# A change to a kernel

A Trainium2 kernel in raw Bass. Each change is traced through the code before it is run; then its result is given, and at the end why.

## The inputs

From the reference program:

~~~python
D_MODEL = 2048
BATCH = 1
SEQ = 256
DEPTH = 1
DEC_BATCH = 1
DEC_SEQ = 64
PAST_LEN = 128
CHUNK = 64
WINDOW = 128
WIN_CHUNKS = WINDOW // CHUNK
HEAD_DIM = 64
ATTN_WIDTH = D_MODEL // 2
N_Q_HEADS = ATTN_WIDTH // HEAD_DIM
N_KV_HEADS = N_Q_HEADS // 4
GQA_GROUP = N_Q_HEADS // N_KV_HEADS
KV_WIDTH = N_KV_HEADS * HEAD_DIM
POOL_WINDOWS = (2, 4, 8, 16)
N_POOL_GROUPS = len(POOL_WINDOWS)
POOL_WIDTH = D_MODEL - ATTN_WIDTH
POOL_GROUP_WIDTH = POOL_WIDTH // N_POOL_GROUPS
POOL_HIST = max(POOL_WINDOWS) - 1
D_FF = 4 * D_MODEL
PLE_DIM = 256
IN_WIDTH = ATTN_WIDTH + 2 * KV_WIDTH + POOL_WIDTH + 2 * D_MODEL
NORM_EPS = 1e-6
MASK_VALUE = -1e30
kernel_name = "chunk_causal_swa_sink_pool_hybrid_step"
_drawn_inputs = setup_inputs
def setup_inputs(seed: int = 0) -> dict:
    key = jax.random.key(seed)
    ks = jax.random.split(key, 24)
    nrm = lambda k, shape, s=1.0: (jax.random.normal(k, shape, jnp.float32) * s)
    gain = lambda k, shape: 1.0 + 0.1 * jax.random.normal(k, shape, jnp.float32)
    return {
        'x_prompt': nrm(ks[0], (BATCH, SEQ, D_MODEL)),
        'x_sample': nrm(ks[1], (DEC_BATCH, DEC_SEQ, D_MODEL)),
        'cache_k': nrm(ks[2], (DEPTH, DEC_BATCH, WINDOW, N_KV_HEADS, HEAD_DIM)),
        'cache_v': nrm(ks[3], (DEPTH, DEC_BATCH, WINDOW, N_KV_HEADS, HEAD_DIM)),
        'state_pool': nrm(ks[4], (DEPTH, DEC_BATCH, POOL_HIST, POOL_WIDTH)),
        'p_prompt': nrm(ks[5], (DEPTH, BATCH, SEQ, PLE_DIM)),
        'p_sample': nrm(ks[6], (DEPTH, DEC_BATCH, DEC_SEQ, PLE_DIM)),
        'g_mix': gain(ks[7], (DEPTH, D_MODEL)),
        'w_in': nrm(ks[8], (DEPTH, D_MODEL, IN_WIDTH), D_MODEL ** -0.5),
        'attn_sinks': nrm(ks[9], (DEPTH, N_Q_HEADS), 0.5),
        'w_branch_a': nrm(ks[10], (DEPTH, ATTN_WIDTH, D_MODEL), ATTN_WIDTH ** -0.5),
        'pool_group_w': nrm(ks[11], (DEPTH, N_POOL_GROUPS, POOL_GROUP_WIDTH, POOL_GROUP_WIDTH), POOL_GROUP_WIDTH ** -0.5),
        'pool_scale': gain(ks[12], (DEPTH, POOL_WIDTH)),
        'w_branch_b': nrm(ks[13], (DEPTH, POOL_WIDTH, D_MODEL), POOL_WIDTH ** -0.5),
        'w_out': nrm(ks[14], (DEPTH, D_MODEL, D_MODEL), D_MODEL ** -0.5),
        'g_mlp': gain(ks[15], (DEPTH, D_MODEL)),
        'w_up': nrm(ks[16], (DEPTH, D_MODEL, D_FF), D_MODEL ** -0.5),
        'w_down': nrm(ks[17], (DEPTH, D_FF, D_MODEL), D_FF ** -0.5),
        'g_ple': gain(ks[18], (DEPTH, D_MODEL)),
        'w_ple_gate': nrm(ks[19], (DEPTH, D_MODEL, D_MODEL), D_MODEL ** -0.5),
        'w_ple_proj': nrm(ks[20], (DEPTH, PLE_DIM, D_MODEL), PLE_DIM ** -0.5),
        'g_ple_post': gain(ks[21], (DEPTH, D_MODEL)),
        'g_final': gain(ks[22], (D_MODEL,)),
    }
def setup_inputs(seed=0):
    import zlib
    import numpy as np
    out = dict(_drawn_inputs(seed))
    spreads = {}
    factors = {'attn_sinks': 8.0, 'g_ple': 4.642}
    for name, (base, spread) in spreads.items():
        noise = np.random.default_rng([zlib.crc32(name.encode()), seed]).standard_normal(out[name].shape)
        drawn = base * np.exp(spread * noise) if base else spread * noise
        out[name] = __import__('jax').numpy.asarray(drawn.astype(out[name].dtype))
    for name, factor in factors.items():
        out[name] = (out[name] * factor).astype(out[name].dtype)
    return out
~~~

## The kernel

This version passes the check below. Parts that the changes do not touch are left out, as marked.

~~~python
from contextlib import ExitStack, contextmanager
import concourse.bass as bass
from concourse import mybir
ALU = mybir.AluOpType
ACT = mybir.ActivationFunctionType
AX = mybir.AxisListType
F32 = mybir.dt.float32
F32R = mybir.dt.float32r
P = 128
D = 2048
SEQ, DEC = 256, 64
T = DEC + SEQ
CHUNK = 64
HD = 64
NH, NKV = 16, 4
FF = 4 * D
PLE = 256
POOL_W = (16, 8, 4, 2)
HIST = max(POOL_W) - 1
EPS = 1e-6
MASK = -1e30
KD = D // P
KA = KD // 2
KP = PLE // P
NPAIR = NKV * HD // P
QPP = KA // NPAIR
FB = 4
KF = FF // P // FB
TILES = 16
UNIT = TILES * P
HALF = UNIT // 2
RAW = 4
SPLIT = 4
BANKS = 4
AHEAD = 2
SPLIT_AFTER = (6, 12)
U_KV = 0
U_Q = U_KV + 2 * NPAIR
U_U = U_Q + KA
U_POOL = U_U + KA
U_MIX = U_POOL + 1
MIX = 6
U_OUT = U_MIX + KA * MIX
U_P0 = U_OUT + KD
U_MLP = U_P0 + 1
U_P1 = U_MLP + (FB - 1) * 2 * KF
U_LAST = U_P1 + 1
U_GATE = U_LAST + 2 * KF
UNITS = U_GATE + KD
C_U = U_U
C_POOL = U_POOL
C_MIX = C_POOL + KA
C_OUT = C_MIX + KA * 8
C_P0 = C_OUT + KD
C_MLP = C_P0 + KD // 2
C_P1 = C_MLP + (FB - 1) * 2 * KF
C_LAST = C_P1 + KD // 2
C_GATE = C_LAST + 2 * KF
assert RAW == 4 and not any(c % BANKS for c in (C_U, C_POOL, C_MIX, C_OUT, C_P0, C_MLP, C_P1, C_LAST, C_GATE))
KX = 3 * CHUNK + SEQ
NB = T // CHUNK
KEYS = 2 * CHUNK
def window(b):
    return 0 if b == 0 else CHUNK * (b + 1)
PL = 2 * HIST + T
PL_S, PL_P = HIST, 2 * HIST + DEC
GROUPS = [(b, p) for p in range(NPAIR) for b in range(NB)]
NG = len(GROUPS)
STEPS = NG + 3
U_STEP = U_Q + QPP
assert U_STEP + STEPS - 1 == U_POOL
DOUBLINGS = [POOL_W[c * P * len(POOL_W) // (KA * P)].bit_length() - 1 for c in range(KA)]
DOUBLED = [sum(DOUBLINGS[:c + 1]) for c in range(KA)]
@contextmanager
def fours(eng, first, end):
    with eng.Fori(0, (end - first) // 4, 1) as k:
        yield k * 4 + first
LAST_BLOCKS = (0, P, T - P)
LAST_NEW = (0, P, 2 * P)
NL = len(LAST_BLOCKS)
Y_PARTS = ((0, 2), (2, 6), (6, 11), (11, KD))
def small_ready(eng, used, full, u, n, o):
    if o % 4 == 3:
        eng.wait_ge(used, 2 * u + o // 4 + 1)
    else:
        eng.wait_ge(full, 6 * n + 3 * (o // 4) + o % 4 + 1)
def encoder_step(nc, x, cache_k, cache_v, hist, p_in, weights, gains, post_scale, sinks, alibi,
                 inv_count, ident_in, y, kv_prompt, kv_sample, pool_out):
    ctx = ExitStack()
    with ctx:
        def sb(name, cols, dt=F32, on=ctx):
            return on.enter_context(nc.sbuf_tensor(name, [P, cols], dt))
        def psum(name):
            return ctx.enter_context(nc.psum_tensor(name, [P, 512], F32))
        def sem(name):
            return ctx.enter_context(nc.semaphore(name))
# ... lines 97 to 101 left out
        kx = h[:, KA * T:KA * T + NPAIR * KX]
# ... lines 103 to 105 left out
            vt = sb("vt", NB * NPAIR * P, F32, early)
            bias = sb("bias", KA * KEYS, F32, early)
            prob = sb("prob", 3 * QPP * KEYS, F32, early)
            prob_t = sb("prob_t", 2 * QPP * P, F32, early)
            odd_sum = prob_t[:, 0:T]
            mx, neg, rs, es, rec = (sb(n, NG * QPP, F32, early) for n in ("mx", "neg", "rs", "es", "rec"))
        xb_hi, xb_lo = sb("xb_hi", KD * T, F32R), sb("xb_lo", KD * T, F32R)
        with ExitStack() as early:
            a_hi, a_lo = sb("a_hi", KA * T, F32R, early), sb("a_lo", KA * T, F32R, early)
            with ExitStack() as earlier:
                q = sb("q", 2 * KA * T, F32, earlier)
            b_hi, b_lo = sb("b_hi", KA * T, F32R, early), sb("b_lo", KA * T, F32R, early)
        e = sb("e", KD * T)
        p_raw = sb("p_raw", KP * T)
        p_hi, p_lo = sb("p_hi", KP * T, F32R), sb("p_lo", KP * T, F32R)
        e_sq = sb("e_sq", T)
        diag = sb("diag", NL * P)
        last_var, last_r = sb("last_var", NL), sb("last_r", NL)
        sb("unused", 4 * KA * T - KD * T - 3 * KP * T - T - NL * (P + 2))
        with ExitStack() as early:
# ... lines 126 to 128 left out
            icnt = sb("icnt", len(POOL_W) * HIST, F32, early)
            hst = sb("hst", KA * HIST, F32, early)
# ... lines 131 to 133 left out
        re = sb("re", T)
        tv = sb("tv", 2 * T)
        sq = sb("sq", 2 * T)
        sumsq, esum = sb("sumsq", T), sb("esum", T)
        r = sb("r", T)
        ones, ident = sb("ones", P), sb("ident", P)
        g_all = sb("g_all", 5 * KD)
        G_MIX, G_MLP, G_PLE, G_POST, G_FIN = range(5)
        pscale = sb("pscale", KA)
        sink = sb("sink", KA)
        def gain(g, c):
            return g_all[:, bass.ds(g * KD + c, 1)]
        def tt(c):
            return bass.ds(c * T, T)
        def duo(t, parity):
            return t[:, parity * T:(parity + 1) * T]
        def x_square(c):
            return duo(tv if c & 2 else sq, c % 2)
        acc = [psum(f"acc{i}") for i in range(BANKS)]
        s_ps, t_ps, o_ps, m_ps = psum("s_ps"), psum("t_ps"), psum("o_ps"), psum("m_ps")
        sums = (m_ps, s_ps)
        raw_in = [sem(f"raw_in{i}") for i in range(RAW)]
        hi_done = sem("hi_done")
        lo_done = sem("lo_done")
        used = sem("used")
        full = sem("full")
        taken = sem("taken")
        first_in = [sem(f"first_in{u}") for u in range(AHEAD)]
        x_in = [sem(f"x_in{i}") for i in range(4)]
        gains_in, const_in = sem("gains_in"), sem("const_in")
# ... lines 164 to 169 left out
        xh, xl = sem("xh"), sem("xl")
        xs = sem("xs")
        xadd, xodd = sem("xadd"), sem("xodd")
        n_mm = sem("n_mm")
        n_var = sem("n_var")
        n_first = sem("n_first")
        n_std = sem("n_std")
        n_r = sem("n_r")
        v_tr, v_copy = sem("v_tr"), sem("v_copy")
        q_zero = sem("q_zero")
        line_a = sem("line_a")
        line_s = sem("line_s")
        dbl = sem("dbl")
        p_d = sem("p_d")
        ph, pl = sem("ph"), sem("pl")
        bh = sem("bh")
        at_qk = sem("at_qk")
        at_s = sem("at_s")
        at_c = sem("at_c")
# ... lines 189 to 201 left out
        zero = sem("zero")
        eh, el = sem("eh"), sem("el")
        e_s, e_add = sem("e_s"), sem("e_add")
        uh, ul = sem("uh"), sem("ul")
        gs = sem("gs")
        gv = sem("gv")
        diag_done = sem("diag_done")
        spread = sem("spread")
        yv = sem("yv")
        CONSTS = 16 * 6
        block = ctx.enter_context(nc.Block())
        @block.sync
        def _(sp):
            def load(u, slot):
                nc.sync.dma_start(raw[:, slot * UNIT:(slot + 1) * UNIT],
                                  weights[bass.ds(u * P, P), :]).then_inc(raw_in[slot], 16)
            def load_half(u, half, done):
                cols = half * HALF
                nc.sync.dma_start(raw[:, u * UNIT + cols:u * UNIT + cols + HALF],
                                  weights[u * P:(u + 1) * P, cols:cols + HALF]).then_inc(done, 16)
            def load_x(i):
                part = slice(i * 4 * T, (i + 1) * 4 * T)
                nc.sync.dma_start(h[:, part], x[:, part]).then_inc(x_in[i], 16)
            nc.sync.dma_start(g_all[:, :], gains).then_inc(gains_in, 16)
            load_half(0, 0, first_in[0])
            load_x(0)
            load_x(1)
            load_half(0, 1, raw_in[0])
            load_x(2)
            load_x(3)
            load_half(1, 0, first_in[1])
            load_half(1, 1, raw_in[1])
            load(2, 2)
            for dst, src in ((pscale, post_scale), (sink, sinks), (icnt, inv_count), (ident, ident_in),
                             (hst, hist), (bias, alibi)):
                nc.sync.dma_start(dst[:, :], src).then_inc(const_in, 16)
            load(3, 3)
            with fours(sp, RAW, UNITS - UNITS % RAW) as u:
                for s in range(RAW):
                    sp.wait_ge(lo_done, 2 * u + (2 * s - 2 * RAW + 2))
                    load(u + s, s)
            for u in range(UNITS - UNITS % RAW, UNITS):
                sp.wait_ge(lo_done, 2 * (u - RAW) + 2)
                load(u, u % RAW)
        @block.gpsimd
        def _(pool):
            nc.gpsimd.memset(odd_sum, 0.0).then_inc(xodd, 1)
            for n in range(KD // 2):
                pool.wait_ge(xs, 2 * n + 2)
                pool.wait_ge(xodd, n + 1)
                nc.gpsimd.tensor_tensor(odd_sum, odd_sum, x_square(2 * n + 1), ALU.add).then_inc(xodd, 1)
            nc.gpsimd.memset(q[:, :], 0.0).then_inc(q_zero, 1)
            def probabilities(g):
                pool.wait_ge(at_r, g + 1)
                pg = prob[:, (g % 3) * QPP * KEYS:(g % 3 + 1) * QPP * KEYS].rearrange("p (c k) -> p c k", c=QPP)
                of = rec[:, g * QPP:(g + 1) * QPP].unsqueeze(2).broadcast_to([P, QPP, KEYS])
                nc.gpsimd.tensor_tensor(pg, pg, of, ALU.mult).then_inc(at_p, 1)
            for g in range(U_U - U_STEP - 1):
                probabilities(g)
            n = 0
            for c in range(KA):
                src = pline[:, (c % 2) * PL:(c % 2 + 1) * PL]
                pool.wait_ge(line_a, c + 1)
                pool.wait_ge(taken, C_U + c + 1)
                for k in range(DOUBLINGS[c]):
                    s = 1 << k
                    if k == 0 and c >= 2:
                        pool.wait_ge(p_d, 2 * c - 2)
                    if k == 1 and c:
                        pool.wait_ge(p_d, 2 * c)
                    dst = pacc[:, (n % 2) * PL:(n % 2 + 1) * PL]
                    if n:
                        pool.wait_ge(dbl, n)
                    nc.gpsimd.tensor_tensor(dst[:, 2 * s - 1:PL], src[:, 2 * s - 1:PL], src[:, s - 1:PL - s],
                                            ALU.add).then_inc(dbl, 1)
                    n += 1
                    src = dst
                if U_U - U_STEP - 1 + c < NG:
                    probabilities(U_U - U_STEP - 1 + c)
            for c in range(KD):
                pool.wait_ge(taken, (C_P0 if c < KD // 2 else C_P1 - KD // 2) + c + 1)
                if c:
                    pool.wait_ge(e_add, c)
                nc.gpsimd.tensor_tensor(e_sq[:, :], e[:, tt(c)], e[:, tt(c)], ALU.mult).then_inc(e_s, 1)
                pool.wait_ge(e_s, c + 1)
                nc.gpsimd.tensor_tensor(esum[:, :], esum[:, :], e_sq[:, :], ALU.add).then_inc(e_add, 1)
        @block.tensor
        def _(pe):
            def unit(u, parity, chunk, bank, depth, x_hi, x_lo, moving=None, ready=None, inner=False):
                for t in range(TILES):
                    o, k = divmod(t, depth)
                    half = t // 8
                    if t % 8 == 0:
                        pe.wait_ge(lo_done, 2 * u + (half + 1))
                    if k == 0 and not (isinstance(chunk, int) and chunk + o < BANKS):
                        pe.wait_ge(taken, chunk + (o - BANKS + 1))
                    if ready:
                        ready(o, k)
                    at = (2 * parity + half) * HALF + (t % 8) * P
                    out = acc[(bank + o) % BANKS][:, 0:T]
                    m = moving(o, k) if moving else k
                    nc.tensor.matmul(out, w_hi[:, at:at + P], x_hi[:, m * T:(m + 1) * T], start=k == 0, stop=False)
                    nc.tensor.matmul(out, w_hi[:, at:at + P], x_lo[:, m * T:(m + 1) * T], start=False, stop=False)
                    mm = nc.tensor.matmul(out, w_lo[:, at:at + P], x_hi[:, m * T:(m + 1) * T],
                                          start=False, stop=k == depth - 1)
                    if t % 8 == 7:
                        mm.then_inc(used, 1)
                    elif inner and k == depth - 1:
                        mm.then_inc(full, 1)
            def partition_sum(n, *sources):
                if n >= 2:
                    pe.wait_ge(n_var, n - 1)
                for i, src in enumerate(sources):
                    mm = nc.tensor.matmul(sums[n % 2][:, 0:T], ones[:, :], src,
                                          start=i == 0, stop=i == len(sources) - 1)
                mm.then_inc(n_mm, 1)
            def step(i):
                if 0 <= i - 3 < NG:
                    g = i - 3
                    b, p = GROUPS[g]
                    pe.wait_ge(at_tc, g + 1)
                    if g:
                        pe.wait_ge(at_l, g)
                    src = prob_t[:, (g % 2) * QPP * P:(g % 2 + 1) * QPP * P].rearrange(
                        "k (c s t) -> k c s t", c=QPP, s=2)
                    for side in range(2):
                        at = (b * NPAIR + p) * P + side * HD
                        out = o_ps[side * HD:(side + 1) * HD, 0:QPP * CHUNK].rearrange("d (c t) -> d c t", c=QPP)
                        mm = nc.tensor.matmul(out, vt[:, at:at + HD], src[:, :, side, :], start=True, stop=True)
                    mm.then_inc(at_o, 1)
                if 0 <= i - 2 < NG:
                    g = i - 2
                    pe.wait_ge(at_p, g + 1)
                    if g:
                        pe.wait_ge(at_tc, g)
                    for c in range(QPP):
                        at = ((g % 3) * QPP + c) * KEYS
                        mm = nc.tensor.transpose(t_ps[:, c * P:(c + 1) * P], prob[:, at:at + KEYS], ident[:, :])
                    mm.then_inc(at_t, 1)
                if i < NG:
                    b, p = GROUPS[i]
                    if i:
                        pe.wait_ge(at_s, i)
                    else:
                        pe.wait_ge(v_copy, 3)
                    if b == 0:
                        pe.wait_ge(taken, U_Q + (p + 1) * QPP)
                    kc = p * KX + window(b)
                    for c in range(QPP):
                        qc = ((p * QPP + c) * NB + b) * P
                        mm = nc.tensor.matmul(s_ps[:, c * KEYS:(c + 1) * KEYS], q[:, qc:qc + P],
                                              kx[:, kc:kc + KEYS], start=True, stop=True)
                    mm.then_inc(at_qk, 1)
            for u in range(U_KV, U_STEP):
                unit(u, u % 2, u, u % BANKS, KD, xa_hi, xa_lo,
                     ready=(lambda o, k: pe.wait_ge(xl, k + 1)) if u == 0 else None)
                if u == 2:
                    pe.wait_ge(xadd, KD // 2)
                    pe.wait_ge(xodd, KD // 2 + 1)
                    partition_sum(0, sumsq[:, :], odd_sum)
            pe.wait_ge(taken, U_Q)
            pe.wait_ge(kv_cache, 32)
            pe.wait_ge(const_in, CONSTS)
            for n in range(NB * NPAIR):
                b, p = divmod(n, NPAIR)
# ... lines 367 to 369 left out
                if n % 4 == 3 or n == NB * NPAIR - 1:
                    mm.then_inc(v_tr, 1)
            for u in range(U_STEP, U_POOL):
                unit(u, u % 2, u, u % BANKS, KD, xa_hi, xa_lo)
                step(u - U_STEP)
            unit(U_POOL, U_POOL % 2, C_POOL, 0, 2, d_hi, d_lo, moving=lambda o, k: o // 2 * 2 + k,
                 ready=lambda o, k: pe.wait_ge(pl, o // 2 * 2 + k + 1), inner=True)
            step(STEPS - 1)
            with pe.Fori(0, KA // 2, 1) as j:
# ... lines 379 to 389 left out
            def embed(u, chunk):
                unit(u, u % 2, chunk, 0, KP, p_hi, p_lo, moving=lambda o, k: k,
                     ready=lambda o, k: pe.wait_ge(el, k + 1), inner=True)
            embed(U_P0, C_P0)
            pe.wait_ge(fa, 2 + KD)
            partition_sum(1, sumsq[:, :])
            def up_down(u0, c0, n, at, between=None):
                with fours(pe, 0, KF) as i:
                    for s in range(4):
                        unit(i + u0 + s, (at + s) % 2, i + c0 + s, s, KD, xa_hi, xa_lo,
                             ready=(lambda o, k: pe.wait_ge(fl, k + 1)) if s == 0 else None)
                if between:
                    between()
                with fours(pe, 0, KF) as i:
                    for s in range(4):
                        unit(i + u0 + (KF + s), (at + s) % 2, i + c0 + (KF + s), s, KF, xb_hi, xb_lo,
                             ready=(lambda o, k: pe.wait_ge(ul, n + (2 + k + 1))) if s == 0 else None)
# ... lines 407 to 409 left out
            def embedding_sum():
                pe.wait_ge(e_add, KD)
                partition_sum(2, esum[:, :])
            up_down(U_LAST, C_LAST, (FB - 1) * KF, U_LAST, embedding_sum)
            def gate(u, s, ready=None):
                unit(u + s, (U_GATE + s) % 2, u + (s + C_GATE - U_GATE), s, KD, xa_hi, xa_lo, ready=ready)
# ... lines 416 to 424 left out
            for i, at in enumerate(LAST_BLOCKS):
                mm = nc.tensor.matmul(m_ps[:, i:i + 1], sumsq[:, at:at + P], ones[:, 0:1], start=True, stop=True)
            mm.then_inc(n_mm, 1)
            pe.wait_ge(fs, 3 * KD)
            for i, at in enumerate(LAST_BLOCKS):
                last = (KD - 1) % 2 * T + at
                mm = nc.tensor.matmul(t_ps[:, i:i + 1], sq[:, last:last + P], ones[:, 0:1], start=True, stop=True)
            mm.then_inc(n_mm, 1)
            for i, at in enumerate(LAST_BLOCKS):
                pe.wait_ge(diag_done, i + 1)
# ... lines 435 to 454 left out
            def rounds(u, at):
                return 4 * u + (16 - 4 * (at % RAW))
            def ahead(u, at, halves=range(2)):
                split(u + AHEAD, at + AHEAD, halves)
            def root(n, var, out, cols=T):
                act.wait_ge(n_var, n + 1)
                nc.scalar.activation(out[:, 0:cols], var[:, 0:cols], ACT.Sqrt).then_inc(n_std, 1)
# ... lines 462 to 496 left out
            def step(i):
                if 0 <= i - 3 < NG:
                    g = i - 3
                    b, p = GROUPS[g]
                    act.wait_ge(at_o, g + 1)
                    dst = a_hi[:, :].rearrange("p (c t) -> p c t", c=KA)[:, p * QPP:(p + 1) * QPP,
                                                                         b * CHUNK:(b + 1) * CHUNK]
                    nc.scalar.activation(dst, o_ps[:, 0:QPP * CHUNK].rearrange("p (c t) -> p c t", c=QPP),
                                         ACT.Copy).then_inc(at_h, 1)
                if 0 <= i - 2 < NG:
                    g = i - 2
                    act.wait_ge(at_t, g + 1)
                    if g >= 2:
                        act.wait_ge(at_o, g - 1)
                    nc.scalar.activation(prob_t[:, (g % 2) * QPP * P:(g % 2 + 1) * QPP * P], t_ps[:, :],
                                         ACT.Copy).then_inc(at_tc, 1)
                if i < NG:
                    act.wait_ge(at_m, i + 1)
                    for c in range(QPP):
                        at = ((i % 3) * QPP + c) * KEYS
                        n = i * QPP + c
                        nc.scalar.activation(prob[:, at:at + KEYS], prob[:, at:at + KEYS], ACT.Exp,
                                             bias=neg[:, n:n + 1], accum_out=rs[:, n:n + 1])
                    mine = slice(i * QPP, (i + 1) * QPP)
                    nc.scalar.activation(es[:, mine], es[:, mine], ACT.Exp).then_inc(at_e, 1)
            def pool_high(c):
                act.wait_ge(p_d, 2 * c + 2)
                nc.scalar.activation(d_hi[:, tt(c)], duo(tv, c % 2), ACT.Copy).then_inc(ph, 1)
# ... lines 525 to 571 left out
            def finish(n, c, g, high, parity):
                square(n, parity)
                nc.scalar.activation(high[:, tt(c)], duo(tv, parity), ACT.Copy, scale=gain(g, c)).then_inc(fh, 1)
                nc.scalar.activation(h[:, tt(c)], duo(tv, parity), ACT.Copy).then_inc(hc, 1)
            def square(n, parity):
                act.wait_ge(fa, n + 1)
                nc.scalar.activation(duo(sq, parity), duo(tv, parity), ACT.Square).then_inc(fs, 1)
            def out_chunks(first, end):
                with fours(act, first, end) as i:
                    for s in range(4):
                        ahead(i + (U_OUT + s), U_OUT + s)
                        act.wait_ge(taken, i + (C_OUT + s + 1))
                        finish(i + s, i + s, G_MLP, xa_hi, s % 2)
# ... lines 585 to 591 left out
            def up(u0, c0, n, at):
                with fours(act, 0, KF) as i:
                    for s in range(4):
                        ahead(i + u0 + s, at + s)
                        act.wait_ge(taken, i + c0 + (s + 1))
                        act.wait_ge(ul, i + n + (s + 1))
                        nc.scalar.activation(duo(sq, s % 2), duo(tv, s % 2), ACT.Square)
                        nc.scalar.activation(xb_hi[:, bass.ds((i + s) * T, T)], duo(tv, s % 2),
                                             ACT.Square).then_inc(uh, 1)
# ... lines 601 to 608 left out
            def last_down(first, end):
                with fours(act, first, end) as i:
                    for s in range(4):
                        ahead(i + (U_LAST + KF + s), U_LAST + KF + s)
                        act.wait_ge(taken, i + (C_LAST + KF + s + 1))
                        finish(i + (KD + s), i + s, G_PLE, xa_hi, s % 2)
# ... lines 615 to 619 left out
            def gate(n, parity):
                act.wait_ge(taken, n + (C_GATE + 1))
                nc.scalar.activation(duo(tv, parity), duo(tv, parity), ACT.Sigmoid).then_inc(gs, 1)
                if isinstance(n, int) and n == KD - 1:
                    nc.scalar.activation(sg[:, 0:1], ones[:, 0:1], ACT.Sqrt)
                act.wait_ge(gv, 3 * n + 3)
                square(n + 2 * KD, parity)
                nc.scalar.activation(h[:, tt(n)], duo(tv, parity), ACT.Copy, scale=gain(G_FIN, n)).then_inc(hc, 1)
# ... lines 628 to 645 left out
        def _(dve):
            def split(u, at, halves=range(2)):
                for half in halves:
                    dve.wait_ge(hi_done, 2 * u + (half + 1))
                    dst = (2 * (at % 2) + half) * HALF
                    src = (at % RAW) * UNIT + half * HALF
                    nc.vector.tensor_tensor(w_lo[:, dst:dst + HALF], raw[:, src:src + HALF],
                                            w_hi[:, dst:dst + HALF], ALU.subtract).then_inc(lo_done, 1)
            def ahead(u, at, halves=range(2)):
                split(u + AHEAD, at + AHEAD, halves)
            def factor(n, var, out, cols=T):
                inverse_root(n, var, out, cols)
                newton(n, var, out, cols)
            def inverse_root(n, var, out, cols=T):
                dve.wait_ge(n_mm, n + 1)
                mean = nc.vector.tensor_scalar(var[:, 0:cols], sums[n % 2][:, 0:cols], 1.0 / D, EPS, ALU.mult, ALU.add)
                if n == 4:
                    mean.then_inc(n_first, 1)
                    dve.wait_ge(n_first, 1)
                    dve.wait_ge(n_mm, n + 2)
                    mean = nc.vector.scalar_tensor_tensor(out=var[:, 0:cols], in0=t_ps[:, 0:cols], scalar=1.0 / D,
                                                          in1=var[:, 0:cols], op0=ALU.mult, op1=ALU.add)
                mean.then_inc(n_var, 1)
                dve.wait_ge(n_std, n + 1)
                nc.vector.reciprocal(out[:, 0:cols], out[:, 0:cols]).then_inc(n_r, 1)
            def newton(n, var, out, cols=T):
                v, f = var[:, 0:cols], out[:, 0:cols]
                dve.wait_ge(n_r, 4 * n + 1)
                nc.vector.tensor_tensor(v, v, f, ALU.mult).then_inc(n_r, 1)
                dve.wait_ge(n_r, 4 * n + 2)
                nc.vector.scalar_tensor_tensor(out=v, in0=v, scalar=-0.5, in1=f,
                                               op0=ALU.mult, op1=ALU.mult).then_inc(n_r, 1)
                dve.wait_ge(n_r, 4 * n + 3)
                nc.vector.scalar_tensor_tensor(out=f, in0=v, scalar=1.5, in1=f,
                                               op0=ALU.add, op1=ALU.mult).then_inc(n_r, 1)
                dve.wait_ge(n_r, 4 * n + 4)
            def clear_sum(n):
                nc.vector.memset(sumsq[:, :], 0.0).then_inc(zero, 1)
                dve.wait_ge(zero, n + 1)
# ... lines 685 to 695 left out
            for c in range(KD):
                dve.wait_ge(xh, c + 1)
                nc.vector.scalar_tensor_tensor(out=xa_lo[:, tt(c)], in0=h[:, tt(c)], scalar=gain(G_MIX, c),
                                               in1=xa_hi[:, tt(c)], op0=ALU.mult, op1=ALU.subtract).then_inc(xl, 1)
                if c == 7:
                    split(0, 0, [1])
            split(1, 1)
            for c in range(0, KD, 2):
                dve.wait_ge(xs, c + 1)
                if c:
                    dve.wait_ge(xadd, c // 2)
                nc.vector.tensor_tensor(sumsq[:, :], sumsq[:, :], x_square(c), ALU.add).then_inc(xadd, 1)
                if c in SPLIT_AFTER:
                    ahead(SPLIT_AFTER.index(c), SPLIT_AFTER.index(c))
# ... lines 710 to 714 left out
            for n, line in enumerate((kx, vx)):
                for p in range(NPAIR):
# ... lines 717 to 720 left out
                    nc.vector.tensor_tensor(line[:, at + 3 * CHUNK:at + KX], acc[u][:, DEC:T], r[:, DEC:T],
                                            ALU.mult).then_inc(taken, 1)
                    if u == 0:
                        ahead(2, 2, [1])
                    if u == 3:
                        ahead(3, 3)
            clear_sum(0)
            def queries(u):
                dve.wait_ge(used, 2 * u + 2)
                at = (u - U_Q) * 2 * T
                for side in range(2):
                    rows = slice(side * HD, (side + 1) * HD)
                    ins = nc.vector.tensor_tensor(
                        q[rows, at:at + 2 * T].rearrange("p (b s t) -> p b s t", b=NB, s=2)[:, :, side, :],
                        acc[u % BANKS][rows, 0:T].rearrange("p (b t) -> p b t", b=NB),
                        r[rows, :].rearrange("p (b t) -> p b t", b=NB), ALU.mult)
                ins.then_inc(taken, 1)
                ahead(u, u)
            dve.wait_ge(q_zero, 1)
            for u in range(U_Q, U_STEP):
                queries(u)
            small = [0]
            def link(ins):
                small[0] += 1
                ins.then_inc(at_c, 1)
                dve.wait_ge(at_c, small[0])
            def step(i):
                if 0 <= i - 3 < NG:
                    g = i - 3
                    b, p = GROUPS[g]
                    dve.wait_ge(at_h, g + 1)
                    rows, cols = slice(p * QPP, (p + 1) * QPP), slice(b * CHUNK, (b + 1) * CHUNK)
                    nc.vector.tensor_tensor(a_lo[:, :].rearrange("p (c t) -> p c t", c=KA)[:, rows, cols],
                                            o_ps[:, 0:QPP * CHUNK].rearrange("p (c t) -> p c t", c=QPP),
                                            a_hi[:, :].rearrange("p (c t) -> p c t", c=KA)[:, rows, cols],
                                            ALU.subtract).then_inc(at_l, 1)
                if 0 <= i - 1 < NG:
                    g = i - 1
                    mine = slice(g * QPP, (g + 1) * QPP)
                    dve.wait_ge(at_e, g + 1)
                    link(nc.vector.tensor_tensor(rs[:, mine], rs[:, mine], es[:, mine], ALU.add))
                    nc.vector.reciprocal(rec[:, mine], rs[:, mine]).then_inc(at_r, 1)
                if i < NG:
                    b, p = GROUPS[i]
                    mine = slice(i * QPP, (i + 1) * QPP)
                    pg = prob[:, (i % 3) * QPP * KEYS:(i % 3 + 1) * QPP * KEYS]
                    pg3 = pg.rearrange("p (c k) -> p c k", c=QPP)
                    dve.wait_ge(at_qk, i + 1)
                    if i >= 3:
                        dve.wait_ge(at_t, i - 2)
                    nc.vector.scalar_tensor_tensor(
                        out=pg, in0=s_ps[:, :], scalar=HD ** -0.5,
                        in1=bias[:, p * QPP * KEYS:(p + 1) * QPP * KEYS], op0=ALU.mult, op1=ALU.add).then_inc(at_s, 1)
                    dve.wait_ge(at_s, i + 1)
                    if b == 1:
                        link(nc.vector.memset(pg3[:, :, 0:CHUNK], MASK))
                    link(nc.vector.tensor_reduce(mx[:, mine], pg3, AX.X, ALU.max))
                    link(nc.vector.tensor_tensor(mx[:, mine], mx[:, mine], sink[:, p * QPP:(p + 1) * QPP], ALU.max))
                    link(nc.vector.tensor_scalar(neg[:, mine], mx[:, mine], -1.0, None, ALU.mult))
                    nc.vector.tensor_tensor(es[:, mine], sink[:, p * QPP:(p + 1) * QPP], neg[:, mine],
                                            ALU.add).then_inc(at_m, 1)
            def pool_mean(c):
                w = POOL_W[c // 2]
# ... lines 784 to 793 left out
                nc.vector.tensor_tensor(pfix[:, :], sums[:, PL_P:PL_P + HIST], icnt[:, g * HIST:(g + 1) * HIST],
                                        ALU.mult).then_inc(p_d, 1)
                dve.wait_ge(p_d, 2 * c + 1)
                nc.vector.tensor_tensor(out[:, DEC:DEC + HIST], pfix[:, :], line[:, PL_P:PL_P + HIST],
                                        ALU.subtract).then_inc(p_d, 1)
            def pool_low(c):
                dve.wait_ge(ph, c + 1)
                nc.vector.tensor_tensor(d_lo[:, tt(c)], duo(tv, c % 2), d_hi[:, tt(c)], ALU.subtract).then_inc(pl, 1)
            dve.wait_ge(const_in, CONSTS)
            for u in range(U_STEP, U_U):
                queries(u)
                step(u - U_STEP)
            for u in range(U_U, U_POOL):
                c = u - U_U
                dve.wait_ge(used, 2 * u + 2)
                if c >= 2:
                    dve.wait_ge(line_s, c - 1)
                line = pline[:, (c % 2) * PL:(c % 2 + 1) * PL]
                ps = acc[u % BANKS]
                nc.vector.tensor_tensor(line[:, PL_S:PL_S + DEC], ps[:, 0:DEC], r[:, 0:DEC], ALU.mult)
                nc.vector.tensor_tensor(line[:, PL_P:PL], ps[:, DEC:T], r[:, DEC:T], ALU.mult).then_inc(taken, 1)
                if c:
                    pool_mean(c - 1)
# ... lines 817 to 821 left out
            for c in range(KA):
# ... lines 823 to 830 left out
                nc.vector.scalar_tensor_tensor(out=b_lo[:, tt(c)], in0=acc[c % BANKS][:, 0:T],
                                               scalar=pscale[:, c:c + 1], in1=b_hi[:, tt(c)], op0=ALU.mult, op1=ALU.subtract).then_inc(taken, 1)
            ahead(U_POOL, U_POOL)
            step(STEPS - 1)
            with dve.Fori(0, KA // 2, 1) as jj:
                for g in range(2):
# ... lines 837 to 840 left out
                    for s in range(4):
                        dve.wait_ge(used, 2 * u + (2 * s + 2))
                        nc.vector.tensor_tensor(sg[:, tt(s)], acc[s][:, 0:T], r[:, :], ALU.mult).then_inc(taken, 1)
                        ahead(u + s, at + s)
                    for s in range(2):
                        dve.wait_ge(used, 2 * u + (2 * 4 + s + 1))
                        dve.wait_ge(ms, j * 4 + (s + 1))
                        nc.vector.tensor_tensor(sg[:, tt(s)], acc[s][:, 0:T], sg[:, tt(s)], ALU.mult).then_inc(taken, 1)
                    ahead(u + 4, at + 4)
                    for s in range(2):
                        dve.wait_ge(used, 2 * u + (2 * 5 + s + 1))
                        dve.wait_ge(ms, j * 4 + (2 + s + 1))
                        nc.vector.tensor_tensor(sg[:, tt(2 + s)], acc[2 + s][:, 0:T], sg[:, tt(2 + s)],
                                                ALU.mult).then_inc(taken, 1)
                        dve.wait_ge(taken, c0 + (6 + s + 1))
                        m = bass.ds((j * 2 + s) * T, T)
                        nc.vector.tensor_tensor(xb_hi[:, m], sg[:, tt(s)], sg[:, tt(2 + s)], ALU.add)
                        nc.vector.tensor_tensor(sg[:, tt(s)], sg[:, tt(s)], sg[:, tt(2 + s)], ALU.add).then_inc(mv, 1)
                        dve.wait_ge(mv, j * 2 + (s + 1))
                        nc.vector.tensor_tensor(xb_lo[:, m], sg[:, tt(s)], xb_hi[:, m], ALU.subtract).then_inc(ml, 1)
                    ahead(u + 5, at + 5)
            def residual(c, bank, out):
                nc.vector.tensor_tensor(out, h[:, tt(c)], acc[bank][:, 0:T], ALU.add).then_inc(taken, 1)
            def finish(n, c, g, high, low, parity):
                dve.wait_ge(fh, n + 1)
                nc.vector.scalar_tensor_tensor(out=low[:, tt(c)], in0=duo(tv, parity), scalar=gain(g, c),
                                               in1=high[:, tt(c)], op0=ALU.mult, op1=ALU.subtract).then_inc(fl, 1)
                add_square(n, parity)
            def add_square(n, parity):
                dve.wait_ge(fs, n + 1)
                dve.wait_ge(fa, n + 2)
                nc.vector.tensor_tensor(sumsq[:, :], sumsq[:, :], duo(sq, parity), ALU.add).then_inc(fa, 1)
            dve.wait_ge(h_in, 16)
            def out_chunks(first, end):
                with fours(dve, first, end) as i:
                    for s in range(4):
                        c = i + s
                        dve.wait_ge(used, 2 * i + (2 * (U_OUT + s) + 2))
                        dve.wait_ge(hc, c + 1)
                        residual(c, s, duo(tv, s % 2))
                        ahead(i + (U_OUT + s), U_OUT + s)
                        finish(c, c, G_MLP, xa_hi, xa_lo, s % 2)
# ... lines 883 to 887 left out
            def embed(u, n):
                for o in range(KD // 2):
                    small_ready(dve, used, full, u, 1 + n, o)
                    nc.vector.tensor_copy(e[:, tt(n * (KD // 2) + o)], acc[o % BANKS][:, 0:T]).then_inc(taken, 1)
                    if o % 4 == 3:
                        ahead(u, u, [o // 4])
# ... lines 894 to 896 left out
            def up(u0, c0, n, at):
                with fours(dve, 0, KF) as i:
                    for s in range(4):
                        dve.wait_ge(used, 2 * i + 2 * u0 + (2 * s + 2))
                        nc.vector.scalar_tensor_tensor(out=duo(tv, s % 2), in0=acc[s][:, 0:T], scalar=0.0,
                                                       in1=r[:, :], op0=ALU.max, op1=ALU.mult).then_inc(taken, 1)
                        ahead(i + u0 + s, at + s)
                        dve.wait_ge(uh, i + n + (s + 1))
                        m = bass.ds((i + s) * T, T)
                        nc.vector.tensor_tensor(xb_lo[:, m], duo(sq, s % 2), xb_hi[:, m], ALU.subtract).then_inc(ul, 1)
# ... lines 907 to 916 left out
            def last_down(first, end):
                with fours(dve, first, end) as i:
                    for s in range(4):
                        dve.wait_ge(used, 2 * i + (2 * (U_LAST + KF + s) + 2))
                        dve.wait_ge(hc, i + (KD + s + 1))
                        residual(i + s, s, duo(tv, s % 2))
                        ahead(i + (U_LAST + KF + s), U_LAST + KF + s)
                        finish(i + (KD + s), i + s, G_PLE, xa_hi, xa_lo, s % 2)
# ... lines 925 to 965 left out
def _tiles(w, np):
    i, o = w.shape
    return w.reshape(i // P, P, o // P, P).transpose(2, 1, 0, 3)
def _units(w, np):
    t = _tiles(w, np)
    per = TILES // t.shape[2]
    n = t.shape[0] // per
    return t.reshape(n, per, P, t.shape[2], P).transpose(0, 2, 1, 3, 4).reshape(n, P, UNIT)
def kernel(**inputs):
# ... lines 975 to 988 left out
    pg = a["pool_group_w"][0][::-1].reshape(len(POOL_W), 2, P, 2, P).transpose(2, 0, 3, 1, 4)
# ... lines 990 to 1003 left out
    def feature_major(s, p):
        t = np.concatenate([s, p]).T
        return np.ascontiguousarray(t.reshape(-1, P, T).transpose(1, 0, 2)).reshape(P, -1)
    def cols(v):
        return v.reshape(-1, P).T
    slope = np.power(np.float32(2.0), np.float32(-8.0) * np.arange(1, NH + 1, dtype=np.float32) / NH)
    dist = np.abs(CHUNK + np.arange(CHUNK)[:, None] - np.arange(KEYS)[None, :]).astype(np.float32)
    alibi = np.stack([-slope[hd] * dist for hd in heads]).astype(np.float32)
    alibi = alibi.reshape(KA, 2 * CHUNK, KEYS).transpose(1, 0, 2).reshape(P, KA * KEYS)
    count = np.minimum(np.array(POOL_W)[:, None], np.arange(1, HIST + 1)[None, :])
    inv_count = np.broadcast_to((1.0 / count).astype(np.float32).reshape(1, -1), (P, len(POOL_W) * HIST))
    sinks = a["attn_sinks"][0][heads].reshape(KA, 2)
    sinks = np.repeat(sinks[:, :, None], CHUNK, axis=2).reshape(KA, P).T
    def cached(c):
        return c[0, 0].reshape(KEYS, NKV * HD)[CHUNK:].T
# ... lines 1019 to 1033 left out
    for name, v in arrays.items():
        v = np.ascontiguousarray(v)
        sent[f"in_{name}"] = v
        args[name] = nc.dram_tensor(f"in_{name}", v.shape, mybir.dt.from_np(v.dtype), kind="ExternalInput").ap()
    for name, shape in outs.items():
        args[name] = nc.dram_tensor(f"out_{name}", shape, F32, kind="ExternalOutput").ap()
    encoder_step(nc, **args)
    got = run_bass_kernel_spmd(nc, [sent], core_ids=[0]).results[0]
    yt = got["out_y"].reshape(P, KD, T).transpose(2, 1, 0).reshape(T, D)
    def rows(v):
        return v.T.reshape(1, 1, KEYS, NKV, HD)
# ... lines 1045 to 1051 left out
~~~

## The check

Each version is built for the chip and then run in the instruction-level simulator with its race detector on. The run must end, and the outputs must be finite and agree with the reference within bounds. A version can fail by a data race, a semaphore race, a deadlock, NaN or inf, wrong values, a read of memory that it has not written, or a refusal by the build. The simulator fills memory that was never written with NaN and refuses most reads of bytes that still belong to an earlier tile.

## Change 1, to the kernel above

~~~diff
--- before.py
+++ after.py
@@ -113,7 +113,7 @@
         with ExitStack() as early:
             a_hi, a_lo = sb("a_hi", KA * T, F32R, early), sb("a_lo", KA * T, F32R, early)
             with ExitStack() as earlier:
-                q = sb("q", 2 * KA * T, F32, earlier)
+                q = sb("q", KA * T, F32, earlier)
             b_hi, b_lo = sb("b_hi", KA * T, F32R, early), sb("b_lo", KA * T, F32R, early)
         e = sb("e", KD * T)
         p_raw = sb("p_raw", KP * T)
@@ -140,7 +140,7 @@
         g_all = sb("g_all", 5 * KD)
         G_MIX, G_MLP, G_PLE, G_POST, G_FIN = range(5)
         pscale = sb("pscale", KA)
-        sink = sb("sink", KA)
+        sink, sink_in = sb("sink", KA), sb("sink_in", 2 * KA)
         def gain(g, c):
             return g_all[:, bass.ds(g * KD + c, 1)]
         def tt(c):
@@ -150,7 +150,10 @@
         def x_square(c):
             return duo(tv if c & 2 else sq, c % 2)
         acc = [psum(f"acc{i}") for i in range(BANKS)]
-        s_ps, t_ps, o_ps, m_ps = psum("s_ps"), psum("t_ps"), psum("o_ps"), psum("m_ps")
+        sm_ps = ctx.enter_context(nc.psum_tensor("sm_ps", [P, 2 * 512], F32))
+        s_ps, m_ps = sm_ps[:, 0:512], sm_ps[:, 512:1024]
+        scores = (s_ps, m_ps)
+        t_ps, o_ps = psum("t_ps"), psum("o_ps")
         sums = (m_ps, s_ps)
         raw_in = [sem(f"raw_in{i}") for i in range(RAW)]
         hi_done = sem("hi_done")
@@ -176,7 +179,7 @@
         n_std = sem("n_std")
         n_r = sem("n_r")
         v_tr, v_copy = sem("v_tr"), sem("v_copy")
-        q_zero = sem("q_zero")
+        sink_done = sem("sink_done")
         line_a = sem("line_a")
         line_s = sem("line_s")
         dbl = sem("dbl")
@@ -208,7 +211,7 @@
         diag_done = sem("diag_done")
         spread = sem("spread")
         yv = sem("yv")
-        CONSTS = 16 * 6
+        CONSTS = 16 * (8 + 4 * NPAIR)
         block = ctx.enter_context(nc.Block())
         @block.sync
         def _(sp):
@@ -232,10 +235,22 @@
             load_half(1, 0, first_in[1])
             load_half(1, 1, raw_in[1])
             load(2, 2)
-            for dst, src in ((pscale, post_scale), (sink, sinks), (icnt, inv_count), (ident, ident_in),
-                             (hst, hist), (bias, alibi)):
+            for dst, src in ((pscale, post_scale), (icnt, inv_count), (ident, ident_in), (hst, hist)):
                 nc.sync.dma_start(dst[:, :], src).then_inc(const_in, 16)
             load(3, 3)
+            for n in range(4 * NPAIR):
+                p, side, odd = n // 4, n // 2 % 2, n % 2
+                to, of = (slice(h * CHUNK, (h + 1) * CHUNK) for h in (odd, side))
+                at, half = p * QPP, QPP // 2
+                nc.sync.dma_start(
+                    bias[to, (at + side * half) * KEYS:(at + (side + 1) * half) * KEYS].rearrange(
+                        "t (c k) -> t c k", c=half),
+                    alibi[of, at * KEYS:(at + QPP) * KEYS].rearrange(
+                        "t (c o k) -> t c o k", c=half, o=2)[:, :, odd, :]).then_inc(const_in, 16)
+            for n in range(4):
+                side, odd = divmod(n, 2)
+                to, of = (slice(h * CHUNK, (h + 1) * CHUNK) for h in (odd, side))
+                nc.sync.dma_start(sink_in[to, side * KA:(side + 1) * KA], sinks[of, :]).then_inc(const_in, 16)
             with fours(sp, RAW, UNITS - UNITS % RAW) as u:
                 for s in range(RAW):
                     sp.wait_ge(lo_done, 2 * u + (2 * s - 2 * RAW + 2))
@@ -250,7 +265,14 @@
                 pool.wait_ge(xs, 2 * n + 2)
                 pool.wait_ge(xodd, n + 1)
                 nc.gpsimd.tensor_tensor(odd_sum, odd_sum, x_square(2 * n + 1), ALU.add).then_inc(xodd, 1)
-            nc.gpsimd.memset(q[:, :], 0.0).then_inc(q_zero, 1)
+            pool.wait_ge(const_in, CONSTS)
+            for n in range(4):
+                side, odd = divmod(n, 2)
+                rows = slice(odd * CHUNK, (odd + 1) * CHUNK)
+                nc.gpsimd.tensor_copy(
+                    sink[rows, :].rearrange("t (p s c) -> t p s c", p=NPAIR, s=2)[:, :, side, :],
+                    sink_in[rows, side * KA:(side + 1) * KA].rearrange("t (p c o) -> t p c o", p=NPAIR, o=2)[:, :, :, odd]
+                ).then_inc(sink_done, 1)
             def probabilities(g):
                 pool.wait_ge(at_r, g + 1)
                 pg = prob[:, (g % 3) * QPP * KEYS:(g % 3 + 1) * QPP * KEYS].rearrange("p (c k) -> p c k", c=QPP)
@@ -323,11 +345,11 @@
                     if g:
                         pe.wait_ge(at_l, g)
                     src = prob_t[:, (g % 2) * QPP * P:(g % 2 + 1) * QPP * P].rearrange(
-                        "k (c s t) -> k c s t", c=QPP, s=2)
+                        "k (s c t) -> k s c t", s=2, c=QPP)
                     for side in range(2):
                         at = (b * NPAIR + p) * P + side * HD
                         out = o_ps[side * HD:(side + 1) * HD, 0:QPP * CHUNK].rearrange("d (c t) -> d c t", c=QPP)
-                        mm = nc.tensor.matmul(out, vt[:, at:at + HD], src[:, :, side, :], start=True, stop=True)
+                        mm = nc.tensor.matmul(out, vt[:, at:at + HD], src[:, side, :, :], start=True, stop=True)
                     mm.then_inc(at_o, 1)
                 if 0 <= i - 2 < NG:
                     g = i - 2
@@ -347,10 +369,14 @@
                     if b == 0:
                         pe.wait_ge(taken, U_Q + (p + 1) * QPP)
                     kc = p * KX + window(b)
-                    for c in range(QPP):
-                        qc = ((p * QPP + c) * NB + b) * P
-                        mm = nc.tensor.matmul(s_ps[:, c * KEYS:(c + 1) * KEYS], q[:, qc:qc + P],
-                                              kx[:, kc:kc + KEYS], start=True, stop=True)
+                    for c in range(QPP // 2):
+                        two = p * QPP + 2 * c
+                        for side in range(2):
+                            rows = slice(side * HD, (side + 1) * HD)
+                            of = q[rows, :].rearrange("d (c t) -> d c t", c=KA)[:, two:two + 2,
+                                                                                b * CHUNK:(b + 1) * CHUNK]
+                            mm = nc.tensor.matmul(scores[side][:, c * KEYS:(c + 1) * KEYS], of,
+                                                  kx[rows, kc:kc + KEYS], start=True, stop=True)
                     mm.then_inc(at_qk, 1)
             for u in range(U_KV, U_STEP):
                 unit(u, u % 2, u, u % BANKS, KD, xa_hi, xa_lo,
@@ -727,16 +753,9 @@
             clear_sum(0)
             def queries(u):
                 dve.wait_ge(used, 2 * u + 2)
-                at = (u - U_Q) * 2 * T
-                for side in range(2):
-                    rows = slice(side * HD, (side + 1) * HD)
-                    ins = nc.vector.tensor_tensor(
-                        q[rows, at:at + 2 * T].rearrange("p (b s t) -> p b s t", b=NB, s=2)[:, :, side, :],
-                        acc[u % BANKS][rows, 0:T].rearrange("p (b t) -> p b t", b=NB),
-                        r[rows, :].rearrange("p (b t) -> p b t", b=NB), ALU.mult)
-                ins.then_inc(taken, 1)
+                nc.vector.tensor_tensor(q[:, (u - U_Q) * T:(u - U_Q + 1) * T], acc[u % BANKS][:, 0:T], r[:, :],
+                                        ALU.mult).then_inc(taken, 1)
                 ahead(u, u)
-            dve.wait_ge(q_zero, 1)
             for u in range(U_Q, U_STEP):
                 queries(u)
             small = [0]
@@ -769,8 +788,11 @@
                     if i >= 3:
                         dve.wait_ge(at_t, i - 2)
                     nc.vector.scalar_tensor_tensor(
-                        out=pg, in0=s_ps[:, :], scalar=HD ** -0.5,
-                        in1=bias[:, p * QPP * KEYS:(p + 1) * QPP * KEYS], op0=ALU.mult, op1=ALU.add).then_inc(at_s, 1)
+                        out=pg.rearrange("p (s k) -> p s k", s=2),
+                        in0=sm_ps[:, :].rearrange("p (s k) -> p s k", s=2)[:, :, 0:QPP // 2 * KEYS],
+                        scalar=HD ** -0.5,
+                        in1=bias[:, p * QPP * KEYS:(p + 1) * QPP * KEYS].rearrange("p (s k) -> p s k", s=2),
+                        op0=ALU.mult, op1=ALU.add).then_inc(at_s, 1)
                     dve.wait_ge(at_s, i + 1)
                     if b == 1:
                         link(nc.vector.memset(pg3[:, :, 0:CHUNK], MASK))
@@ -800,6 +822,7 @@
                 dve.wait_ge(ph, c + 1)
                 nc.vector.tensor_tensor(d_lo[:, tt(c)], duo(tv, c % 2), d_hi[:, tt(c)], ALU.subtract).then_inc(pl, 1)
             dve.wait_ge(const_in, CONSTS)
+            dve.wait_ge(sink_done, 4)
             for u in range(U_STEP, U_U):
                 queries(u)
                 step(u - U_STEP)
~~~

### Trace

1. Hunks in order.
   - `q` shrinks from `2 * KA * T` to `KA * T`.
   - `sink_in` is added, `[P, 16]` fp32.
   - `s_ps` and `m_ps` become halves of a two-bank `sm_ps`; `scores` names them.
   - `q_zero` is replaced by `sink_done`.
   - `CONSTS` becomes `16 * (8 + 4 * NPAIR)`.
   - The `bias` and `sink` loads become eight `bias` pieces and four `sink_in` pieces.
   - Pool drops the memset of `q` and does four copies into `sink`.
   - PE reads `prob_t` as `(s c t)`, and scores use 64-row operands into two banks.
   - `queries` is one multiply.
   - The score evacuation uses 3-D views.
   - DVE gains a wait on `sink_done`.

2. Constants: KA = 8, NPAIR = 2, QPP = 4, KEYS = 128, T = 320, NB = 5, NG = 10, U_Q = 4, U_STEP = 8, U_U = 12, U_POOL = 20.

3. Space. `q` lies where `b_hi, b_lo` later lie (`2 * KA * T`), so its shrinking moves no address and the peak there is still `b_lo`. The `unused` filler subtracts from `4 * KA * T`, which is still the extent. Net growth is `sink_in`, 64 bytes per partition. The total cannot be formed because several allocations are left out, and the growth is small.

4. PSUM count: four `acc`, two in `sm_ps`, then `t_ps` and `o_ps`, eight banks in all. `sm_ps[:, 512:1024]` starts at byte 2048, so each half is one bank. Every score matmul output there is 128 columns wide inside one bank.

5. Constant DMAs: 4 whole loads, 8 for `bias`, 4 for `sink_in`, 16 in all, giving 256. `CONSTS` = 16 * (8 + 8) = 256. Every printed wait on `const_in` uses `CONSTS`, the full total, so no partial count can be met by mixed completions. Can SP be stuck before issuing them? `load(2, 2)` and `load(3, 3)` carry no wait, and the first `lo_done` wait comes afterwards.

6. Bias layout. For n = 0: p 0, side 0, odd 0; rows 0:64, columns 0:256, from alibi rows 0:64, chunks 0 and 2. For n = 3: side 1, odd 1; rows 64:128, slots 2 and 3, from alibi rows 64:128, chunks 1 and 3. For n = 7: p 1, at = 4, slots 6 and 7, from chunks 5 and 7. So `bias[(odd,t), p*4 + side*2 + c2]` holds alibi of side, chunk `p*4 + 2*c2 + odd`. The eight pieces cover all 128 rows by 8 slots once. In both views the later dims stay inside a partition. The generator's `h` is local to it and does not disturb the tensor `h`.

7. Sink layout. `sink_in[odd rows, side*8 + c] = sinks[side rows, c]`. Pool writes slot `p*4 + side*2 + c2` from column `p*4 + c2*2 + odd`, shapes [64, 2, 2] on both sides. That agrees with step 6. Partitions match in source and destination, and both are SBUF, so the GpSimd copies are legal. They follow `pool.wait_ge(const_in, CONSTS)` and overlap nowhere, so Q7 cores running apart do no harm.

8. Does `sink` reach DVE in time? `dve.wait_ge(sink_done, 4)` needs all four increments and stands before `step(0)`. Could the Pool wait close a cycle? Pool needs only SP's unconditioned DMAs and the earlier `xs` work, neither of which depends on DVE steps.

9. The lost `q_zero` wait. It ordered the memset before DVE writes to `q`; both halves of every remaining chunk are now written by `queries`, so zeros are not needed. Did it also order Pool's reads of `x_square` before later overwrites of `tv` and `sq`? `partition_sum(0)` follows `pe.wait_ge(xodd, KD // 2 + 1)`, and DVE waits for `n_mm` before forming `r`. That covers the same ground.

10. Score operands. At i = 0, side 0, c = 0: `of` is `q[0:64]`, chunks 0 and 1, tokens 0:64, 128 stationary columns in order (odd, t). Moving is `kx[0:64, 0:128]`; out is `s_ps[:, 0:128]`. Side 1 uses rows 64:128 of both, to `m_ps`. For i = 9: b 4, p 1, window 320, kc = 448 + 320, end 896 = 2 * 448, inside `kx`. The old form multiplied zeros for the cross side, so a 64-deep sum per side gives the same scores. Is the two-dim stationary pattern legal? It starts at partition 0 or 64 and takes further dims as element steps, which the 4-D operand pattern allows; 128 columns fit.

11. Row tiles. The two sides use row groups starting at 0 and 64, which may run concurrently. The Trainium skill's tensor engine tiling material says different row tiles must not write one bank at the same time. Side 0 always goes to `s_ps`, side 1 always to `m_ps`, so the condition is met. `at_qk` sits on the last matmul only; the TensorE page states that matmuls complete in program order, so its completion covers all four.

12. Is `q` ready? At i = 0 the wait is `taken` >= 8, the increments of units 4..7 included. At i = 5 it is 12, all eight chunks. `queries` writes `q[:, (u-4)*320 : (u-3)*320]`, token order as in `acc` and `r`, matching `b * CHUNK`.

13. `m_ps` conflicts. `partition_sum(0)` wrote it and DVE read it in `inverse_root(0)`; DVE passes the `n_std` and `n_r` chain before any query, and PE waits on `taken`. For later groups `pe.wait_ge(at_s, i)` follows a read of both banks. `partition_sum(1)` and `(2)` come after waits on `fa` and `e_add`, past the last `at_s`. The V transposes' PSUM targets are left out; `v_copy` >= 3 stands before i = 0.

14. Evacuation. `pg` as [P, 2, 256]; in0 is `sm_ps` as [P, 2, 512] cut to 256; bias as [P, 2, 256]. Only one input is in PSUM, so the PSUM page's limit of one holds. Columns 256:512 of each bank are not read. The MASK memset at b = 1 covers all slots and rows, still right.

15. Output side. Each 128-column transpose block is slot `side*2 + c2` with columns (odd, t), so flat `prob_t` is (side, c2, odd, t), which is `s c t` with c = 2*c2 + odd. `src[:, side, :, :]` is [128, 4, 64] in chunk order, matching `o_ps` and `a_hi`. The maxima, sums and `rec` are per partition and slot, so their order follows.

16. Reuse of `q` bytes by `b_hi`: the last `q` read is at i = 9, whose `at_qk` 10 DVE awaited before publishing `at_m` 10, ahead of the pool chunks.

17. No fault was found. The riskiest new access is the pair of score matmuls on different row groups with `m_ps` now shared; `scores[side]` with `pe.wait_ge(at_s, i)` closes it. Some risk remains in the left-out uses of `s_ps` and `m_ps` and in the builder's handling of the new views. The forecast is a pass.

Verdict before the run: it passes the check (chance of passing: 84 in 100).

### Result

The version was refused by the build.

~~~text
AssertionError: matmul: the stationary operand (lhsT) lowers to [[2560, 64], [320, 2], [1, 64]], which must be a [K, M] pattern with exactly one free dimension (got 3 dims including the partition dim); slice or rearrange lhsT so its free dims merge (the compiler back end: "RHS AP can only have one free dimension")
  line 1063, in kernel: encoder_step(nc, **args)
  line 310, in encoder_step: @block.tensor
  line 400, in _: step(u - U_STEP)
  line 378, in step: mm = nc.tensor.matmul(scores[side][:, c * KEYS:(c + 1) * KEYS], of,
~~~

## Trying a fix

The message prints the stationary operand of the score matmul. [2560, 64] is the partition dim, row pitch KA * T = 2560 over 64 rows; [320, 2] is two chunks T apart; [1, 64] is one block's tokens. The slice `[:, two:two + 2, b * CHUNK:(b + 1) * CHUNK]` leaves two free dims, since a step of 320 over runs of 64 cannot merge, and `lhsT` may have only one. The change's new layout of `q`, chunk after chunk, brings this about. Step 10 accepted the pattern wrongly. A repair can put (odd, t) of a chunk pair in 128 adjacent columns for each block. Laying `q` out as (pair, block, odd, token) does so in the multiply of `queries`, without zeros, copies or extra matmuls. The other printed stationary operands have one free dim.

~~~diff
--- before.py
+++ after.py
@@ -371,10 +371,8 @@
                     kc = p * KX + window(b)
                     for c in range(QPP // 2):
-                        two = p * QPP + 2 * c
+                        qc = ((p * (QPP // 2) + c) * NB + b) * P
                         for side in range(2):
                             rows = slice(side * HD, (side + 1) * HD)
-                            of = q[rows, :].rearrange("d (c t) -> d c t", c=KA)[:, two:two + 2,
-                                                                                b * CHUNK:(b + 1) * CHUNK]
-                            mm = nc.tensor.matmul(scores[side][:, c * KEYS:(c + 1) * KEYS], of,
+                            mm = nc.tensor.matmul(scores[side][:, c * KEYS:(c + 1) * KEYS], q[rows, qc:qc + P],
                                                   kx[rows, kc:kc + KEYS], start=True, stop=True)
                     mm.then_inc(at_qk, 1)
@@ -754,6 +752,9 @@
             def queries(u):
                 dve.wait_ge(used, 2 * u + 2)
-                nc.vector.tensor_tensor(q[:, (u - U_Q) * T:(u - U_Q + 1) * T], acc[u % BANKS][:, 0:T], r[:, :],
-                                        ALU.mult).then_inc(taken, 1)
+                two, odd = divmod(u - U_Q, 2)
+                nc.vector.tensor_tensor(
+                    q[:, two * 2 * T:(two + 1) * 2 * T].rearrange("p (b s t) -> p b s t", b=NB, s=2)[:, :, odd, :],
+                    acc[u % BANKS][:, 0:T].rearrange("p (b t) -> p b t", b=NB),
+                    r[:, :].rearrange("p (b t) -> p b t", b=NB), ALU.mult).then_inc(taken, 1)
                 ahead(u, u)
             for u in range(U_Q, U_STEP):
~~~

Each pair takes 2 * T = 640 = NB * P columns, so `q[rows, qc:qc + P]` is one run of 128; the last starts at (3 * 5 + 4) * 128 = 2432 and ends at 2560, the end of `q`. Column order stays (odd, t), and `taken` still rises once per chunk. Later `queries` write pairs 2 and 3 while pairs 0 and 1 are read. What remains is a second fault that the refusal hid, in the two-bank view or in left-out uses of `m_ps`. Chance of passing: 85 in 100.

The patched version failed with a data race.

~~~text
RaceCondition: Serialization hazard (Pool instruction with Q7 core 4 reading SBUF partitions 64-79 then Pool instruction with Q7 core 0 reading SBUF partitions 64-79): the earlier instruction is Pool instruction #14 and engine Pool is only synchronized with Pool instructions through #13 when the current instruction issues; two Q7 cores both reading, or both writing, the same 16 SBUF partitions at the same time can corrupt data and hang the Pool engine (seen on trn2 hardware). Make the Pool engine wait for the earlier instruction's completion before it issues the current one.
Earlier instruction:
I-168 :  PL TensorTensor wait:S[xodd]>=8 out=[dt.float32@prob_t_set:[[1024, 128], [1, 320]]] in=[dt.float32@prob_t_set:[[1024, 128], [1, 320]], dt.float32@tv_set+320:[[640, 128], [1, 320]]] op=AluOpType.add  update:S[xodd]++1
Current instruction:
[cut]
~~~

### A second try, on top of the first

The refusal is gone, so the first try mended its fault; a second one that the refusal hid now shows. The earlier instruction is Pool's last `odd_sum` add, n = 7, with wait `xodd` >= 8; it spans 128 partitions, so core 4 has 64-79. The current instruction is cut, but core 0 on 64-79 fits a `tensor_copy` into `sink[rows, :]` with odd = 1, which starts at partition 64. Step 7 judged overlap by bytes only. The change's `pool.wait_ge(const_in, CONSTS)` follows DMAs, not the add, whose increment takes `xodd` to 9. A repair can be a wait for 9, or an explicit drain, before the copies. The same slip stands behind them: `probabilities(0)` puts core 4 on 64-79 again, ordered only through DVE, so a direct wait on `sink_done` belongs there. The copies among themselves keep each partition on one core.

~~~diff
--- before.py
+++ after.py
@@ -266,4 +266,5 @@
                 pool.wait_ge(xodd, n + 1)
                 nc.gpsimd.tensor_tensor(odd_sum, odd_sum, x_square(2 * n + 1), ALU.add).then_inc(xodd, 1)
+            pool.wait_ge(xodd, KD // 2 + 1)
             pool.wait_ge(const_in, CONSTS)
             for n in range(4):
@@ -274,4 +275,5 @@
                     sink_in[rows, side * KA:(side + 1) * KA].rearrange("t (p c o) -> t p c o", p=NPAIR, o=2)[:, :, :, odd]
                 ).then_inc(sink_done, 1)
+            pool.wait_ge(sink_done, 4)
             def probabilities(g):
                 pool.wait_ge(at_r, g + 1)
~~~

`xodd` gets one increment from the memset and eight from the adds, so 9 means that the last add has finished, its reads included. `sink_done` gets one from each of four copies, so 4 clears the way for the 128-partition multiplies. Both counts come from earlier Pool work alone, so neither wait can deadlock. No space or address changes. The run stopped early, before the scores, so a fault in the two-bank `sm_ps` path may still be hidden. Chance of passing: 86 in 100.

The patched version passed the check.

The passing run confirms the layout of `q` and the scores in two banks, but no chip ran the patched version. The two patches together cure both faults and keep the change; they give up only the overlap of the `sink` copies with the last `odd_sum` add. No run tested `pool.wait_ge(sink_done, 4)` alone, and DVE's own wait on `sink_done`, passed on through `at_r`, already stands before `probabilities(0)`. So the same slip did not stand behind the copies, and that second wait adds no needed order; the wait on `xodd` is the one that mends the race. The race message's current instruction is cut, so that it is a copy with odd = 1 is inferred from the cores and partitions that the message names and from the printed Pool code. No further printed place needs mending.

## Why change 1 failed

The first rule comes from the build: lhsT must be a [K, M] pattern with exactly one free dimension. The old kernel met it because `queries` wrote the two sides next to each other and PE read `q[:, qc:qc + P]`, one contiguous run.

The second rule comes from the race message. Two Q7 cores must not both read, or both write, the same 16 partitions at the same time, even where the bytes differ, and the cores are counted from the operand's start partition. Core 0 serves partitions 64-79 in an operand that starts at 64; core 4 serves them in one that starts at 0. Before the change every Pool compute operand started at partition 0, so each core kept its own partitions and the start of the next instruction did not matter. The copies with odd = 1 broke that, and `pool.wait_ge(const_in, CONSTS)` waits for DMAs, not for earlier Pool work.

On a chip. The build refuses this version, so no program exists and nothing reaches a chip.

The trace in hindsight. Step 10 went wrong. It reached the operand, asked "Is the two-dim stationary pattern legal?" and closed with "which the 4-D operand pattern allows; 128 columns fit". The general operand encoding was assumed to cover the stationary operand, though it only bounds what an instruction can encode, and the build's narrower demand was not considered. The printed code gave a strong hint: every stationary slice printed from the old kernel, such as `w_hi[:, at:at + P]`, `vt[:, at:at + HD]` and `q[:, qc:qc + P]`, is one contiguous run.

Step 7 went wrong too, with "overlap nowhere, so Q7 cores running apart do no harm". It compared the bytes of the copies with each other. It did not compare which core serves which partitions in the 128-partition instruction before them.

Step 9 says the `n_mm` route "covers the same ground" as `q_zero`. For the operands of the odd sums the chain does hold, since PE waits for `xodd` at `KD // 2 + 1`. That orders DVE after Pool's adds; it does not order Pool's own next instruction after them.

To carry over. When a change slices a matmul's stationary operand through a multi-dim view, write out its [step, count] pairs and check that the free dims merge into one: the outer step must equal the inner step times the inner count. Patterns that are fine for the moving operand or the output do not vouch for lhsT. When a change gives Pool an operand with a new start partition, count the Q7 cores from that start. Where another core read the same 16 partitions in earlier Pool work and the new instruction reads them too, or both write them, the earlier work must be complete before the new instruction issues. A wait on its semaphore orders this, and so does a chain of waits through another engine.
